# A change to a kernel

A Trainium2 kernel in raw Bass. Each change is traced through the code before it is run; then its result is given, and at the end why.

## The inputs

From the reference program:

~~~python
D_MODEL = 1024
BATCH = 1
SEQ = 256
DEPTH = 1
DEC_BATCH = 8
DEC_SEQ = 1
PAST_LEN = 2048
PAGE_SIZE = 128
GDN_HEADS = 4
GDN_DK = 128
GDN_DV = 128
CONV_WIDTH = 4
GDN_CHUNK = 64
MLA_HEADS = 4
MLA_NOPE = 128
MLA_ROPE = 64
MLA_V = 128
MLA_Q_RANK = 384
MLA_KV_RANK = 256
ROPE_THETA = 10000.0
Q_BLOCK = 128
MLA_SCALE = (MLA_NOPE + MLA_ROPE) ** -0.5
MEM_TOKENS = 256
X_HEADS = 4
X_HEAD_DIM = D_MODEL // X_HEADS
N_EXPERTS = 32
TOP_K = 4
D_FF = D_MODEL
SWIGLU_LIMIT = 7.0
SWIGLU_ALPHA = 1.702
NORM_EPS = 1e-6
GDN_QK_W = GDN_HEADS * GDN_DK
GDN_V_W = GDN_HEADS * GDN_DV
CONV_CH = 2 * GDN_QK_W + GDN_V_W
MLA_OUT_W = MLA_HEADS * MLA_V
MIX_WIDTH = GDN_V_W + MLA_OUT_W
IN_SPLITS = (CONV_CH, GDN_V_W, GDN_HEADS, GDN_HEADS, MLA_Q_RANK, MLA_KV_RANK, MLA_ROPE)
IN_COLS = CONV_CH + GDN_V_W + 2 * GDN_HEADS + MLA_Q_RANK + MLA_KV_RANK + MLA_ROPE
kernel_name = 'hybrid_gdn_mla_xmem_moe_step'
~~~

The reference program's inputs, by name, type and shape:

~~~text
x_prompt: float32 [1, 256, 1024]
x_sample: float32 [8, 1, 1024]
state_gdn: float32 [1, 8, 4, 128, 128]
state_conv: float32 [1, 8, 3, 1536]
cache_latent: float32 [160, 1, 128, 256]
cache_krope: float32 [160, 1, 128, 64]
page_table: int32 [8, 16]
cache_mem_k: float32 [1, 8, 256, 4, 256]
cache_mem_v: float32 [1, 8, 256, 4, 256]
mem_prompt: float32 [1, 256, 1024]
norm_mix: float32 [1, 1024]
w_in: float32 [1, 1024, 2760]
conv_w: float32 [1, 4, 1536]
a_log: float32 [1, 4]
dt_bias: float32 [1, 4]
gdn_norm: float32 [1, 128]
q_norm: float32 [1, 384]
w_uq: float32 [1, 384, 4, 192]
kv_norm: float32 [1, 256]
w_uk: float32 [1, 256, 4, 128]
w_uv: float32 [1, 256, 4, 128]
w_out: float32 [1, 1024, 1024]
norm_x: float32 [1, 1024]
mem_norm: float32 [1, 1024]
w_xq: float32 [1, 1024, 1024]
w_xk: float32 [1, 1024, 1024]
w_xv: float32 [1, 1024, 1024]
w_xo: float32 [1, 1024, 1024]
norm_ffn: float32 [1, 1024]
w_router: float32 [1, 1024, 32]
b_router: float32 [1, 32]
w_e1: float32 [1, 32, 1024, 2048]
b_e1: float32 [1, 32, 2048]
w_e2: float32 [1, 32, 1024, 1024]
b_e2: float32 [1, 32, 1024]
norm_final: float32 [1024]
~~~

## The kernel

This version passes the check below. Parts that the changes do not touch are left out, as marked.

~~~python
import numpy as np
import concourse.bass as bass
from concourse import mybir
F32 = mybir.dt.float32
BF16 = mybir.dt.bfloat16
I32 = mybir.dt.int32
ALU = mybir.AluOpType
ACT = mybir.ActivationFunctionType
AX = mybir.AxisListType.X
P = 128
D = 1024
KD = D // P
SEQ, DEC = 256, 8
TOK = SEQ + DEC
NT = 3
ROWS = (P, P, DEC)
H = 4
CHUNK = 64
CONV = 1536
CB = CONV // P
# ... lines 21 to 30 left out
MEM = 256
# ... lines 32 to 36 left out
C_ID, C_ONE, C_TRI, C_BLK, C_LVL = 0, 128, 256, 384, 512
# ... lines 38 to 51 left out
V_CONV, V_MIX, V_MEM, V_X, V_FFN, V_Q, V_GDN, V_ALL = 0, 48, 56, 64, 72, 80, 83, 84
# ... lines 53 to 83 left out
        self.sem, self.n = sem, 0
    def link(self, eng, ins):
        self.n += 1
        ins.then_inc(self.sem, 1)
        eng.wait_ge(self.sem, self.n)
class Arena:
    def __init__(self, tensor, at):
        self.tensor, self.at = tensor, at
    def take(self, shape, dt=F32):
        n = int(np.prod(shape[1:])) * (2 if dt is BF16 else 4) // 4
        ap = self.tensor[0:shape[0], self.at:self.at + n]
        self.at += n
        assert self.at <= self.tensor.shape[1], self.at
        if dt is not F32:
            ap = ap.bitcast(dt)
        if len(shape) > 2:
            names = "abcd"[:len(shape) - 1]
            ap = ap.rearrange(f"p ({' '.join(names)}) -> p {' '.join(names)}", **{k: n for k, n in zip(names, shape[1:])})
        return ap
def rep(ap, shape):
    return ap.unsqueeze(len(ap.shape)).broadcast_to(shape)
def rep1(ap, shape):
    return ap.unsqueeze(1).broadcast_to(shape)
def cols(t):
    return slice(t * P, t * P + ROWS[t])
def build(nc, x_prompt, x_sample, state_gdn, state_conv, cache_latent, cache_krope, page_table,
# ... lines 110 to 115 left out
    def sem(name, lasting=False):
        s = nc.alloc_semaphore(name)
        if not lasting:
            recent.append(s)
        return s
# ... lines 121 to 127 left out
    vec = keep("vec", [P, V_ALL])
    res = keep("res", [P, NT, D])
    xnT = keep("xnT", [P, KD, TOK])
    arena = keep("arena", [P, ARENA])
    small = keep("small", [P, 64])
    ps = nc.alloc_psum_tensor("ps", [P, 8, 512], F32)
    def c_(at, n=P, rows=P):
        return cst[0:rows, at:at + n]
    ident = c_(C_ID)
    dve_chain, act_chain, pool_chain = (Chain(sem(n, True)) for n in ("dve_steps", "act_steps", "pool_steps"))
    stored = sem("outputs_stored", True)
    n_stored = [0]
    def store(eng, dst, src):
# ... lines 141 to 146 stand in the diff
    x_factors, row_made, row_moved = sem("input_factors"), sem("factor_row_made"), sem("factor_row_moved")
    w_in_loaded = [sem(f"w_in{k}_loaded") for k in range(KD)]
# ... lines 149 to 151 left out
    def norm_steps(tag, src, tiles, gain_at, ready, ready_at, at, dst=None, kept=None, banks=range(8)):
        squared, varied, rooted, scaled = (sem(f"{tag}_{n}") for n in ("squared", "varied", "rooted", "scaled"))
        turned, emptied = sem(f"{tag}_turned"), sem(f"{tag}_emptied")
# ... lines 155 to 159 left out
        def squares(act):
            act.wait_ge(ready, ready_at)
            for t in tiles:
                act_chain.link(act, nc.scalar.activation(junk[0:ROWS[t], :], src[0:ROWS[t], t, :], ACT.Square,
                                                        accum_out=small[0:ROWS[t], t:t + 1]))
            nc.scalar.copy(small[:, 3:4], small[:, 3:4]).then_inc(squared, 1)
            act.wait_ge(varied, 1)
            nc.scalar.activation(small[:, 4:4 + n], small[:, 4:4 + n], ACT.Sqrt).then_inc(rooted, 1)
# ... lines 168 to 172 left out
        def scale(dve, i):
            t, place = tiles[i], i % 2 if kept is None else i
            if i >= 2 and kept is None:
                dve.wait_ge(turned, 2 * (i - 1))
            nc.vector.tensor_scalar(xs[0:ROWS[t], place, :], src[0:ROWS[t], t, :], small[0:ROWS[t], 8 + t:9 + t], None, ALU.mult).then_inc(scaled, 1)
        def turn(pe, i):
            r, place = ROWS[tiles[i]], i % 2 if kept is None else i
            pe.wait_ge(scaled, i + 1)
            for j in range(2):
# ... lines 182 to 186 left out
                last.then_inc(turned, 1)
        def take_out(dve, i):
            r = ROWS[tiles[i]]
            for j in range(2):
                dve.wait_ge(turned, 2 * i + j + 1)
                nc.vector.tensor_tensor(dst[:, 4 * j:4 * j + 4, cols(tiles[i])],
                                        ps[:, banks[(2 * i + j) % nb], :].rearrange("p (k n) -> p k n", k=4)[:, :, 0:r],
                                        rep(vec[:, gain_at + 4 * j:gain_at + 4 * j + 4], [P, 4, r]), ALU.mult).then_inc(emptied, 1)
        return squares, factors, scale, turn, take_out, emptied
    def normed_transposed(tag, src, tiles, *rest_of, **named):
        squares, factors, scale, turn, take_out, _ = norm_steps(tag, src, tiles, *rest_of, **named)
# ... lines 198 to 214 left out
    qkv = heads.take([P, CB, TOK])
# ... lines 216 to 222 left out
    AT_SIG = heads.at
    sig = heads.take([P, CB, TOK])
# ... lines 225 to 230 stand in the diff
    st = keepers.take([P, DEC * H, P])
    otok = keepers.take([P, NT, H, P])
    S = keepers.take([P, H, P])
    gsb = keepers.take([P, 104])
    eg = keepers.take([P, 104])
    gw = keepers.take([P, 8, NT * H])
# ... lines 237 to 275 left out
    rk = keepers.take([P, NT, 2 * H])
# ... lines 277 to 297 left out
    qk_ready, v_ready = sem("conv_qk_ready"), sem("conv_v_ready")
# ... lines 299 to 311 left out
    ap = {n: sem("att_" + n) for n in ("scored", "max", "exp", "probs", "turned", "pt_ready", "out")}
# ... lines 313 to 325 left out
    for _ in range(2):
# ... lines 327 to 334 left out
    def load_sequence(pool, b):
        for slots, rows in ((lat_slots, lat_rows), (kr_slots, kr_rows)):
            pool.indirect_dma_start(slots[b % NSLOT].rearrange("p i n -> p (i n)"), None, rows,
# ... lines 338 to 340 left out
    G_CUM, G_TOT, G_CH, G_SMP, G_BSMP, G_LEFT = 0, 8, 16, 32, 64, 96
    slots = Arena(arena, AT_SLOTS)
# ... lines 343 to 351 stand in the diff
    g1 = {n: sem("gdn_" + n) for n in (
        "squared", "summed", "added", "rooted", "inverted", "neg_abs", "exp", "plus1", "ln", "gates", "sums", "sums_read",
        "exp_sums", "rows_exp", "rows_made", "rows_off", "row_min", "dec_exp", "betas", "betas_read", "turned", "turned_read",
        "products")}
    with nc.Block() as block:
        @block.sync
        def _(sp):
# ... lines 359 to 383 left out
            sp.wait_ge(stored, n_stored[0])
# ... lines 385 to 388 left out
            load_sequence(pool, 0)
# ... lines 390 to 397 stand in the diff
                    for k in range(4):
                        last = pe.transpose(ps[:, 2 * t + j, k * P:(k + 1) * P], res[:, t, (4 * j + k) * P:(4 * j + k + 1) * P], ident)
                    last.then_inc(x_turned, 1)
# ... lines 401 to 403 left out
            last.then_inc(x_turned, 1)
            pe.wait_ge(x_moved, 5)
            for k in range(KD):
                pe.wait_ge(w_in_loaded[k], 16)
                for c in range(FIRST):
                    last = pe.matmul(ps[:, c, 0:TOK], win[:, k, c * P:(c + 1) * P], xnT[:, k, :],
# ... lines 410 to 415 stand in the diff
                    for t in range(NT):
                        r = ROWS[t]
                        last = pe.matmul(ps[:, 7, cols(t)], small[0:r, 8 + t:9 + t].broadcast_to([r, P]), c_(C_ID, r, r), start=True, stop=True)
# ... lines 419 to 541 left out
            for h in range(H):
# ... lines 543 to 549 left out
                last.then_inc(ap["scored"], 1)
# ... lines 551 to 570 left out
            for h in range(H):
                pe.wait_ge(ap["probs"], h + 1)
                if h == 2:
# ... lines 574 to 576 left out
                    pe.matmul(ps[0:DEC, 3, 0:DEC * H], krT[:, SEQ:TOK], qrp[:, 0, :, 0:H], start=False, stop=True).then_inc(ml["snew"], 1)
# ... lines 578 to 581 left out
                last.then_inc(ap["turned"], 1)
            for h in range(H):
                pe.wait_ge(ap["pt_ready"], h + 1)
# ... lines 585 to 587 left out
                pe.matmul(ps[:, bank, P:SEQ], vtok[:, 1, h * P:(h + 1) * P], pT[:, h, SEQ:384], start=False, stop=True).then_inc(ap["out"], 1)
        @block.vector
        def _(dve):
            link = lambda ins: dve_chain.link(dve, ins)
            link(nc.vector.memset(small[:, :], 0.0))
# ... lines 593 to 601 stand in the diff
                    nc.vector.tensor_tensor(xnT[:, 4 * j:4 * j + 4, cols(t)], ps[:, 2 * t + j, :].rearrange("p (k n) -> p k n", k=4),
                                            rep(vec[:, V_MIX + 4 * j:V_MIX + 4 * j + 4], [P, 4, P]), ALU.mult).then_inc(x_moved, 1)
            dve.wait_ge(x_turned, 5)
            nc.vector.tensor_tensor(xnT[:, :, SEQ:TOK], ps[:, 4, 0:KD * DEC].rearrange("p (k n) -> p k n", k=KD),
                                    rep(vec[:, V_MIX:V_MIX + KD], [P, KD, DEC]), ALU.mult).then_inc(x_moved, 1)
            dve.wait_ge(x_rooted, 1)
            nc.vector.reciprocal(small[:, 8:8 + NT], small[:, 4:4 + NT]).then_inc(x_factors, 1)
# ... lines 609 to 614 stand in the diff
            dve.wait_ge(hist_turned, 1)
            nc.vector.tensor_copy(cs[:, :, :, 0:3], ps[:, 7, 0:CB * 24].rearrange("p (c b j) -> p c b j", c=CB, j=3)).then_inc(hist_moved, 1)
            for c in range(CB):
                dve.wait_ge(conv_proj, c + 1)
                nc.vector.tensor_tensor(cs[:, c, :, 3], ps[:, c % FIRST, SEQ:TOK], row[:, SEQ:TOK], ALU.mult)
# ... lines 620 to 641 left out
            nc.vector.tensor_tensor(qkv[:, 0:2 * H, :], qkv[:, 0:2 * H, :], sig[:, 0:2 * H, :], ALU.mult).then_inc(qk_ready, 1)
            nc.vector.tensor_tensor(qkv[:, 2 * H:CB, :], qkv[:, 2 * H:CB, :], sig[:, 2 * H:CB, :], ALU.mult).then_inc(v_ready, 1)
            dve.wait_ge(v_ready, 1)
# ... lines 645 to 740 left out
            for t in range(2):
                dve.wait_ge(g1["betas"], t + 1)
                nc.vector.tensor_tensor(LT[:, t], decT[:, t], ps[:, (6, 3)[t], :].rearrange("p (h n) -> p h n", h=H), ALU.mult).then_inc(g1["betas_read"], 1)
            for t in range(2):
                dve.wait_ge(g1["turned"], t + 1)
# ... lines 746 to 748 left out
                nc.vector.tensor_tensor(vb[:, t], vt, rep(gw[:, 7, 4 * t:4 * t + 4], [P, H, P]), ALU.mult).then_inc(g1["turned_read"], 1)
# ... lines 750 to 752 left out
            def negative_max(h):
                dve.wait_ge(ap["scored"], h + 1)
                for a in (0, SEQ):
                    nc.vector.tensor_tensor(sc[:, h, a:a + P], ps[:, SC_BANKS[h], a:a + P], c_(C_CAUS), ALU.add)
                link(nc.vector.tensor_copy(sc[:, h, P:SEQ], ps[:, SC_BANKS[h], P:SEQ]))
                m = mx[:, 2 * h:2 * h + 2]
                nc.vector.tensor_reduce(m[:, 0:1], sc[:, h, 0:P], AX, ALU.max)
                link(nc.vector.tensor_reduce(m[:, 1:2], sc[:, h, P:384], AX, ALU.max))
                nc.vector.tensor_scalar(m, m, -MLA_SCALE, None, ALU.mult).then_inc(ap["max"], 1)
            def scaled(h):
                dve.wait_ge(ap["exp"], h + 1)
# ... lines 764 to 766 left out
                nc.vector.tensor_scalar(sc[:, h, P:384], sc[:, h, P:384], total[:, 1:2], None, ALU.mult).then_inc(ap["probs"], 1)
# ... lines 768 to 777 left out
            nc.vector.tensor_tensor(snew, ps[0:DEC, 3, 0:DEC * H].rearrange("p (b h) -> p b h", b=DEC), rep(c_(C_ID, DEC, DEC), [DEC, DEC, H]), ALU.mult).then_inc(ml["snew_read"], 1)
# ... lines 779 to 789 stand in the diff
            act.dma_start(vrow[V_CONV:V_MIX, :], conv_w[0].rearrange("j (c p) -> (j c) p", p=P)).then_inc(vec_loaded, 16)
# ... lines 791 to 816 left out
            nc.scalar.activation(sig, qkv[:, :, :], ACT.Sigmoid).then_inc(sig_done, 1)
# ... lines 818 to 820 left out
            nc.scalar.activation(sq[:, :, :], qkv[:, 0:2 * H, :], ACT.Square).then_inc(g1["squared"], 1)
# ... lines 822 to 828 left out
            nc.scalar.activation(rk, rk, ACT.Sqrt).then_inc(g1["rooted"], 1)
# ... lines 830 to 860 left out
            def exps(h):
                act.wait_ge(ap["max"], h + 1)
                for i, (a, b) in enumerate(((0, P), (P, 384))):
                    n = 2 * h + i
                    last = nc.scalar.activation(sc[:, h, a:b], sc[:, h, a:b], ACT.Exp, bias=mx[:, n:n + 1], scale=MLA_SCALE,
                                                accum_out=small[:, 38 + n:39 + n])
                last.then_inc(ap["exp"], 1)
# ... lines 868 to 884 left out
    def sampled_pe(pe, k):
# ... lines 886 to 899 left out
        def score():
            sb, sm_ = (k - 1) // 4, (k - 1) % 4
            pe.wait_ge(sa["even_moved"], 2 * k)
            pe.wait_ge(sa["odd_moved"], 2 * k)
            if sm_ == 0 and sb > 0:
                pe.wait_ge(sa["exp"], sb)
            for j in range(3):
                for i in range(4):
                    keys = KT[:, (k - 1) % 2, i // 2, :]
                    a = (0, P, 2 * P)[j] if i % 2 == 0 else (3 * P, 4 * P, 2 * P)[j]
                    lhs = qlp[:, j, sb, :] if j < 2 else qrp[:, i % 2, sb, :]
                    last = pe.matmul(ps[32 * i:32 * i + 32, 7, sm_ * P:(sm_ + 1) * P], lhs, keys[:, a:a + P],
                                     start=(j == 0), stop=(j == 2), tile_position=(0, 32 * i))
            last.then_inc(sa["scored"], 1)
# ... lines 914 to 951 left out
    def sampled_act(act, k):
        b, m = k // 4, k % 4
        def even(p):
            act.wait_ge(sa["even_turned"], 2 * k + p + 1)
            if k >= 2:
                act.wait_ge(sa["scored"], k - 1)
# ... lines 958 to 960 left out
        if b > 0 and m == 1:
# ... lines 962 to 964 left out
            nc.scalar.activation(Pb[:, :], ps[:, 7, :], ACT.Exp, bias=nmax[:, b - 1:b], scale=MLA_SCALE,
                                 accum_out=lsum[:, b - 1:b]).then_inc(sa["exp"], 1)
# ... lines 967 to 988 left out
        return range(k, k + PER_HEAD)
# ... lines 990 to 1007 stand in the diff
                nc.vector.tensor_copy(X[:, t], ps[:, 2 + t, :].rearrange("p (h n) -> p h n", h=H)).then_inc(x_ready, 1)
            for m in range(1, LEVELS):
                if m + 1 < LEVELS:
                    for t in range(2):
                        dve.wait_ge(y_made, 2 * (m - 1) + t + 1)
                        nc.vector.tensor_tensor(CT[:, t], LT[:, t], level(m + 1), ALU.mult).then_inc(c_ready, 1)
                for k in level_steps(m, False):
                    sampled_dve(dve, k)
                for t in range(2):
                    dve.wait_ge(z_made, 2 * (m - 1) + t + 1)
                    if m + 1 < LEVELS:
                        nc.vector.tensor_tensor(X[:, t], X[:, t], ps[:, t, :].rearrange("p (h n) -> p h n", h=H), ALU.subtract)
# ... lines 1020 to 1025 stand in the diff
                nc.vector.tensor_copy(wT[:, t], ps[:, 2 + t, :].rearrange("p (h n) -> p h n", h=H))
        @block.scalar
# ... lines 1028 to 1044 left out
            for k in range(STEP_SCAN):
                sampled_pool(pool, k)
# ... lines 1047 to 1053 stand in the diff
            for m in range(1, LEVELS):
                for t in range(2):
                    if m > 1:
                        pe.wait_ge(c_ready, 2 * (m - 2) + t + 1)
                    pe.wait_ge(x_ready, 2 * (m - 1) + t + 1)
# ... lines 1059 to 1072 left out
            for t in range(2):
                pe.wait_ge(x_ready, 2 * (LEVELS - 1) + t + 1)
                for h in range(H):
                    pe.matmul(ps[:, t, h * P:(h + 1) * P], XT[:, t, h, :], vb[:, t, h, :], start=True, stop=True)
# ... lines 1077 to 1083 stand in the diff
            for k in range(STEP_SCAN, STEP_HEAD):
                sampled_act(act, k)
# ... lines 1086 to 1090 left out
        def _(dve):
            for i in range(NC):
                t, r = i // 2, CHUNK * (i % 2)
                rows = slice(r, r + CHUNK)
                if i == 0:
                    nc.vector.tensor_copy(vnew[rows, t], u[rows, t]).then_inc(v_ready, 1)
                else:
                    dve.wait_ge(seen, i)
                    nc.vector.tensor_tensor(vnew[rows, t], u[rows, t], ps[rows, 0, :].rearrange("p (h n) -> p h n", h=H), ALU.subtract).then_inc(v_ready, 1)
                for k in chunk_steps(i, 0):
                    sampled_dve(dve, k)
                dve.wait_ge(add_made, i + 1)
                for h in range(H):
                    made = ps[:, 1, h * P:(h + 1) * P]
                    a = G_CH + 2 * (4 * t + h) + i % 2
                    if i == 0:
                        last = nc.vector.tensor_copy(S[:, h, :], made)
                    else:
                        last = nc.vector.scalar_tensor_tensor(S[:, h, :], S[:, h, :], eg[:, a:a + 1], made, ALU.mult, ALU.add)
# ... lines 1110 to 1121 stand in the diff
                t, r = i // 2, CHUNK * (i % 2)
                rows = slice(r, r + CHUNK)
                if i > 0:
                    pe.wait_ge(s_ready, i)
# ... lines 1126 to 1146 stand in the diff
    wk, wv, wout, wxq, wxo = (weight(at) for at in (AT_WK, AT_WV, AT_WOUT, AT_WXQ, AT_WXO))
    memt = Arena(arena, AT_MEMT).take([P, 2, D])
    mem_loaded, wk_loaded, wv_loaded, wout_loaded, wxq_loaded, wxo_loaded = (
        sem(n, True) for n in ("mem_loaded", "wk_loaded", "wv_loaded", "wout_loaded", "wxq_loaded", "wxo_loaded"))
    def load_w_out(sp, half):
        k = slice(4 * half, 4 * half + 4)
        sp.dma_start(wout[:, k], w_out[0, 512 * half:512 * (half + 1)].rearrange("(k p) n -> p k n", p=P)).then_inc(wout_loaded, 16)
    gn = {n: sem("gnorm_" + n) for n in ("sig", "var", "root", "ready", "turned")}
# ... lines 1155 to 1161 stand in the diff
            for half in range(2):
                load_w_out(sp, half)
            store(sp, gdn_prompt[0, 0].rearrange("h k v -> k h v"), S[:, :, :])
# ... lines 1165 to 1167 left out
            sp.wait_ge(sm["updated"], H)
            store(sp, gdn_sample[0].rearrange("b h k v -> k (b h) v"), st[:, :, :])
        @block.scalar
        def _(act):
            sampled_act(act, STEP_HEAD)
            act.wait_ge(sm["seen"], 1)
# ... lines 1174 to 1183 left out
            for k in range(STEP_HEAD, STEPS):
                sampled_pool(pool, k)
# ... lines 1186 to 1196 stand in the diff
            dve.wait_ge(sm["seen"], 1)
            s_k, s_q, k_t, v_t = ps[:, 0, 0:P], ps[:, 0, P:2 * P], ps[:, 1, 0:P], ps[:, 1, P:2 * P]
# ... lines 1199 to 1208 left out
            last.then_inc(sm["read"], 1)
            sampled_dve(dve, STEP_HEAD + 1)
            z = rest[:, :, Z0:Z0 + H * P]
            for h in range(H):
                if h == 1:
                    dve.wait_ge(sm["read"], 1)
# ... lines 1215 to 1221 left out
                dve.wait_ge(sm["outer"], h + 1)
# ... lines 1223 to 1226 left out
                last.then_inc(sm["updated"], 1)
                for k in head_steps(h):
                    sampled_dve(dve, k)
                if h == 2:
                    dve.wait_ge(gn["root"], 1)
                    link(nc.vector.reciprocal(gw[:, 1, :], gw[:, 1, :]))
                    nc.vector.tensor_tensor(o3, o3, rep(gw[:, 1, :], [P, NT * H, P]), ALU.mult).then_inc(gn["ready"], 1)
            for t in range(NT):
                dve.wait_ge(gn["turned"], t + 1)
                nc.vector.tensor_scalar(yT[:, 0:H, cols(t)], ps[:, t, :].rearrange("p (h n) -> p h n", h=H)[:, :, 0:ROWS[t]],
# ... lines 1237 to 1243 stand in the diff
            for h in range(H):
                pe.matmul(ps[32 * h:32 * h + DEC, 0, 2 * P:2 * P + 1], qk[:, h, :], c_(C_ONE, 1), start=True, stop=True, tile_position=(0, 32 * h))
            pe.wait_ge(state_loaded, 16)
            for padded, a in ((kz, 0), (qz, P)):
# ... lines 1248 to 1251 left out
            last.then_inc(sm["seen"], 1)
            sampled_pe(pe, STEP_HEAD)
            sampled_pe(pe, STEP_HEAD + 1)
            pe.wait_ge(sm["read"], 1)
            for h in range(H):
                if h >= 2:
                    pe.wait_ge(sm["updated"], h - 1)
                rows = slice(32 * h, 32 * h + DEC)
                for j in range(2):
                    last = pe.matmul(ps[:, 2 * (h % 2) + j, :], krow[rows, :], delta[rows, 4 * j:4 * j + 4, :], start=True, stop=True, tile_position=(32 * h, 0))
                last.then_inc(sm["outer"], 1)
# ... lines 1263 to 1265 left out
            for t in range(NT):
                pe.wait_ge(sm["updated"], 3 if t < 2 else 4)
# ... lines 1268 to 1270 left out
                last.then_inc(gn["turned"], 1)
    clear_semaphores()
    jn = {n: sem("join_" + n) for n in ("turned", "max", "exp", "coef", "coef_turned", "ready", "summed", "out_ready", "out", "y")}
# ... lines 1274 to 1311 left out
        link = lambda ins: dve_chain.link(dve, ins)
# ... lines 1313 to 1381 left out
    def load_cross_weights(sp):
# ... lines 1383 to 1386 left out
        sp.dma_start(wv, w_xv[0].rearrange("(k p) n -> p k n", p=P)).then_inc(wv_loaded, 16)
        sp.wait_ge(stored, states_stored)
        sp.dma_start(wxq, w_xq[0].rearrange("(k p) n -> p k n", p=P)).then_inc(wxq_loaded, 16)
    memT = Arena(arena, AT_WXO).take([P, KD, MEM])
    squares, factors, scale, turn, take_out, _ = norm_steps("mem", memt, (0, 1), V_MEM, mem_loaded, 16, AT_WXO + KD * MEM, dst=memT, banks=(5, 6))
# ... lines 1392 to 1414 left out
    mk = Arena(arena, AT_QX).take([P, 2, D])
    mkT = Arena(arena, AT_MKT).take([P, KD, MEM])
    mv = Arena(arena, AT_MV).take([P, 2, D])
    qxT = Arena(arena, AT_QX).take([P, KD, TOK])
    oxT = xnT
    G = 4
    Kx = Arena(arena, AT_WK).take([P, G, 2, D])
    Vx = Arena(arena, AT_WV).take([P, G, 2, D])
    kx_loaded = [sem(f"xkey{b}_loaded", True) for b in range(G)]
    vx_loaded = sem("xvalue_loaded", True)
    squares, factors, scale, turn, take_out, x_emptied = norm_steps("x", res, (0, 1, 2), V_X, x_loaded, 32, AT_WOUT, banks=(6, 7))
    keys_stored = [0]
    RING = 12
    AT_RING = (AT_MEMT, AT_WOUT, AT_MV, AT_MKT, *(AT_WK + 2048 * i for i in range(4)), *(AT_WV + 2048 * i for i in range(4)))
    ring = [arena[:, at:at + 2048] for at in AT_RING]
    full = [sem(f"ring{s}_full", True) for s in range(RING)]
    free = [sem(f"ring{s}_free", True) for s in range(RING)]
    FILLS = 24
    def fill(sp, n, e):
# ... lines 1434 to 1438 left out
        else:
            k = 2 * ((n - 16) // 2)
            src = w_e2[0, bass.ds(e + x, 1), k * P:(k + 2) * P, :].rearrange("a (k p) n -> p (a k) n", p=P)
            sp.dma_start(ring[s].rearrange("p (k n) -> p k n", k=2), src).then_inc(full[s], 16)
    after_wxq = Arena(arena, AT_WXQ)
    scx = after_wxq.take([P, 8, MEM])
# ... lines 1445 to 1451 stand in the diff
        def _(sp):
            fill(sp, 0, 0)
            sp.wait_ge(kv_moved, 4)
            store(sp, memk_prompt[0, 0].rearrange("(t p) h n -> p t (h n)", p=P), mk)
            keys_stored[0] = n_stored[0]
            for b in range(G):
                sp.dma_start(Kx[:, b], cache_mem_k[0, b].rearrange("(s p) h n -> p s (h n)", p=P)).then_inc(kx_loaded[b], 16)
            sp.wait_ge(kv_moved, 8)
            store(sp, memv_prompt[0, 0].rearrange("(t p) h n -> p t (h n)", p=P), mv)
# ... lines 1461 to 1463 left out
        def _(pe):
            def memory_part(i):
                t, n = PARTS[i]
                w = wk if i < 4 else wv
# ... lines 1468 to 1473 stand in the diff
                    for s in range(2):
# ... lines 1475 to 1494 stand in the diff
                            for t in range(2):
# ... lines 1496 to 1538 stand in the diff
            def part_out(i):
                t, n = PARTS[i]
                dve.wait_ge(kv_made, i + 1)
                nc.vector.tensor_copy((mk if i < 4 else mv)[:, t, n * 512:(n + 1) * 512], ps[:, i % 4, :]).then_inc(kv_moved, 1)
            def negative_max(h):
                dve.wait_ge(cx["scored"], h + 1)
                m = small[:, 30 + 2 * h:32 + 2 * h]
                link(nc.vector.tensor_reduce(m, ps[:, 4 + h, :].rearrange("p (q n) -> p q n", q=2), AX, ALU.max))
                nc.vector.tensor_scalar(m, m, -X_SCALE, None, ALU.mult).then_inc(cx["max"], 1)
            def probs_out(h):
                dve.wait_ge(cx["turned"], h + 1)
# ... lines 1550 to 1556 stand in the diff
                if i < NT:
                    take_out(dve, i)
# ... lines 1559 to 1583 stand in the diff
                                          "pt_ready", "out", "o_moved_act", "o_moved_dve", "o_turned", "o_done")}
    XPARTS = 3
    MAXR = -(-TOK // SLOTS)
# ... lines 1587 to 1615 left out
    after_wxq = Arena(arena, AT_WXQ)
# ... lines 1617 to 1664 left out
    with nc.Block() as block:
# ... lines 1666 to 1714 left out
        def _(pe):
# ... lines 1716 to 1794 left out
            def score(n):
                pe.wait_ge(sx["moved_act"], 2 * n + 2)
                pe.wait_ge(sx["moved_dve"], 2 * n + 2)
                for j in range(2):
                    for h in range(H):
                        last = pe.matmul(ps[32 * h:32 * h + 32, 4, 0:MEM], qpad[:, 2 * h + j, n, :], KTx[:, n % 2, 2 * h + j, :],
                                         start=(n == 0 and j == 0), stop=(n == DEC - 1 and j == 1), tile_position=(0, 32 * h))
                last.then_inc(sx["scored"], 1)
# ... lines 1803 to 1958 left out
        def _(act):
# ... lines 1960 to 1969 left out
            def squares(t, half=None):
                a, b = (0, D) if half is None else (512 * half, 512 * (half + 1))
                at = 3 if half == 0 else t
                return nc.scalar.activation(junk[t][0:ROWS[t], a:b], res[0:ROWS[t], t, a:b], ACT.Square, accum_out=stat[0:ROWS[t], at:at + 1])
# ... lines 1974 to 2060 left out
            def squares(t, a, b, at):
                act_chain.link(act, nc.scalar.activation(glu[0:ROWS[t], a:b], res[0:ROWS[t], t, a:b], ACT.Square, accum_out=small[0:ROWS[t], at:at + 1]))
# ... lines 2063 to 2169 left out
            nc.vector.tensor_scalar(pS[:, :], pS[:, :], small[:, 48:49], None, ALU.mult).then_inc(sx["probs"], 1)
# ... lines 2171 to 2173 left out
            nc.vector.tensor_copy(pST.rearrange("p s b h -> p s h b"), ps[:, 5, 0:2 * P].rearrange("p (s h b) -> p s h b", s=2, h=H)[:, :, :, 0:16]).then_inc(sx["pt_ready"], 1)
# ... lines 2175 to 2363 left out
~~~

## The check

Each version is built for the chip and then run in the instruction-level simulator with its race detector on. The run must end, and the outputs must be finite and agree with the reference within bounds. A version can fail by a data race, a semaphore race, a deadlock, NaN or inf, wrong values, a read of memory that it has not written, or a refusal by the build. The simulator fills memory that was never written with NaN and refuses most reads of bytes that still belong to an earlier tile.

## Change 1, to the kernel above

~~~diff
--- before.py
+++ after.py
@@ -141,6 +141,7 @@
         n_stored[0] += 16
         eng.dma_start(dst, src).then_inc(stored, 16)
     const_loaded, ident_loaded, x_loaded, vec_loaded = sem("const_loaded"), sem("ident_loaded"), sem("x_loaded", True), sem("vec_loaded")
+    gain_loaded, gain_turned = sem("gain_loaded"), sem("gain_turned")
     vec_turned, vec_moved, small_cleared = sem("vec_turned"), sem("vec_moved"), sem("small_cleared")
     tile_loaded = [sem(f"x_tile{t}_loaded") for t in range(NT)]
     x_turned, x_moved, x_rooted = sem("input_turned"), sem("input_moved"), sem("input_rooted")
@@ -225,6 +226,7 @@
     row = heads.take([P, TOK])
     junk_x = Arena(arena, AT_SIG).take([P, D])
     vrow = Arena(arena, AT_SIG + D).take([V_ALL, P])
+    gain_row = Arena(arena, AT_SIG + D + P).take([KD, P])
     yT = xnT
     AT_SLOTS = 2 * CACHED
     keepers = Arena(arena, AT_STATES)
@@ -343,9 +345,11 @@
     decT, X, CT, qTe, iT, kd, LT, kbe, vb, XT = (slots.take([P, 2, H, P]) for _ in range(10))
     Y, u, vnew, wT = decT, decT, X, CT
     for_sample = Arena(arena, AT_SLOTS)
-    kz, qz = (for_sample.take([P, H, DEC, DEC]) for _ in range(2))
-    qk = for_sample.take([P, H, DEC])
+    kz, qz = (keepers.take([P, H, DEC, DEC]) for _ in range(2))
+    qk = keepers.take([P, H, DEC])
     delta = for_sample.take([P, DEC, P])
+    def level(m):
+        return rep1(c_(C_LVL + m * P), [P, H, P])
     g, beta = gw[:, 6, :].rearrange("p (t h) -> p t h", h=H), gw[:, 7, :].rearrange("p (t h) -> p t h", h=H)
     state_loaded = sem("state_loaded", True)
     decay_loaded = sem("decay_loaded")
@@ -390,8 +394,8 @@
         @block.tensor
         def _(pe):
             pe.wait_ge(ident_loaded, 16)
-            pe.wait_ge(vec_loaded, 7 * 16)
-            pe.transpose(ps[:, 7, 0:V_ALL], vrow[:, :], c_(C_ID, V_ALL, V_ALL)).then_inc(vec_turned, 1)
+            pe.wait_ge(gain_loaded, 16)
+            pe.transpose(ps[:, 5, 0:KD], gain_row[:, :], c_(C_ID, KD, KD)).then_inc(gain_turned, 1)
             for t in range(2):
                 pe.wait_ge(tile_loaded[t], 16)
                 for j in range(2):
@@ -410,6 +414,9 @@
                                      start=(k == 0), stop=(k == KD - 1))
                     if k == KD - 1:
                         last.then_inc(conv_proj, 1)
+                if k == 1:
+                    pe.wait_ge(vec_loaded, 7 * 16)
+                    pe.transpose(ps[:, 7, 0:V_ALL], vrow[:, :], c_(C_ID, V_ALL, V_ALL)).then_inc(vec_turned, 1)
                 if k == 2:
                     pe.wait_ge(vec_moved, 1)
                     pe.wait_ge(x_factors, 1)
@@ -593,9 +600,8 @@
             nc.vector.memset(small[:, 48:49], EPS).then_inc(small_cleared, 1)
             nc.vector.memset(rest[:, 2, :], 0.0).then_inc(rest_cleared, 1)
             nc.vector.memset(cp[:, :, 0:TAPS - 1], 0.0)
-            dve.wait_ge(vec_turned, 1)
-            nc.vector.tensor_copy(vec[:, :], ps[:, 7, 0:V_ALL]).then_inc(vec_moved, 1)
-            dve.wait_ge(vec_moved, 1)
+            dve.wait_ge(gain_turned, 1)
+            link(nc.vector.tensor_copy(vec[:, V_MIX:V_MIX + KD], ps[:, 5, 0:KD]))
             for t in range(2):
                 for j in range(2):
                     dve.wait_ge(x_turned, 2 * t + j + 1)
@@ -609,6 +615,8 @@
             dve.wait_ge(x_factors, 1)
             for j in range(4):
                 nc.vector.tensor_copy(small[32 * j:32 * j + DEC, 11:12], small[0:DEC, 10:11])
+            dve.wait_ge(vec_turned, 1)
+            nc.vector.tensor_copy(vec[:, :], ps[:, 7, 0:V_ALL]).then_inc(vec_moved, 1)
             dve.wait_ge(row_made, 1)
             nc.vector.tensor_copy(row, ps[:, 7, 0:TOK]).then_inc(row_moved, 1)
             dve.wait_ge(row_moved, 1)
@@ -779,11 +787,14 @@
             for t in range(2):
                 dve.wait_ge(g1["products"], t + 1)
                 kk, qk = (ps[:, bank, :].rearrange("p (h n) -> p h n", h=H) for bank in KV_BANKS[t])
-                nc.vector.tensor_tensor(LT[:, t], LT[:, t], kk, ALU.mult)
+                link(nc.vector.tensor_tensor(LT[:, t], LT[:, t], kk, ALU.mult))
                 nc.vector.tensor_tensor(iT[:, t], decT[:, t], qk, ALU.mult)
+                link(nc.vector.tensor_tensor(CT[:, t], LT[:, t], level(0), ALU.mult))
+                nc.vector.tensor_tensor(XT[:, t], rep1(ident, [P, H, P]), CT[:, t], ALU.subtract)
         @block.scalar
         def _(act):
             act.dma_start(cst[:, 0:P], const_f32[:, 0:P]).then_inc(ident_loaded, 16)
+            act.dma_start(gain_row[:, :], norm_mix[0].rearrange("(k p) -> k p", p=P)).then_inc(gain_loaded, 16)
             for at, v, n in ((V_MIX, norm_mix, KD), (V_MEM, mem_norm, KD), (V_X, norm_x, KD),
                              (V_FFN, norm_ffn, KD), (V_Q, q_norm, 3), (V_GDN, gdn_norm, 1)):
                 act.dma_start(vrow[at:at + n, :], v[0].rearrange("(k p) -> k p", p=P)).then_inc(vec_loaded, 16)
@@ -990,18 +1001,12 @@
     def chunk_steps(i, second):
         k = STEP_SCAN + PER_CHUNK * (2 * i + second)
         return range(k, k + PER_CHUNK)
-    x0, x_turned, x_ready = sem("inv_first"), sem("inv_turned"), sem("inv_x_ready")
+    x_turned, x_ready = sem("inv_turned"), sem("inv_x_ready")
     c_ready, y_made, y_moved, z_made = sem("inv_c_ready"), sem("inv_y_made"), sem("inv_y_moved"), sem("inv_z_made")
     uw_made = sem("uw_made")
     with nc.Block() as block:
-        def level(m):
-            return rep1(c_(C_LVL + m * P), [P, H, P])
         @block.vector
         def _(dve):
-            link = lambda ins: dve_chain.link(dve, ins)
-            for t in range(2):
-                link(nc.vector.tensor_tensor(CT[:, t], LT[:, t], level(0), ALU.mult))
-                nc.vector.tensor_tensor(XT[:, t], rep1(ident, [P, H, P]), CT[:, t], ALU.subtract).then_inc(x0, 1)
             for t in range(2):
                 dve_chain.link(dve, nc.vector.tensor_tensor(CT[:, t], LT[:, t], level(1), ALU.mult))
                 dve.wait_ge(x_turned, t + 1)
@@ -1020,6 +1025,11 @@
                     nc.vector.tensor_tensor(XT[:, t], XT[:, t], ps[:, 2 + t, :].rearrange("p (h n) -> p h n", h=H), ALU.subtract).then_inc(x_ready, 1)
                 for k in level_steps(m, True):
                     sampled_dve(dve, k)
+            q_s, k_s = (qkv[:, i * H:(i + 1) * H, SEQ:TOK] for i in range(2))
+            for padded, x in ((kz, k_s), (qz, q_s)):
+                dve_chain.link(dve, nc.vector.memset(padded, 0.0))
+                nc.vector.tensor_copy(padded.rearrange("p h b n -> p h (b n)")[:, :, 0:DEC * DEC:DEC + 1], x)
+            nc.vector.tensor_tensor(qk, q_s, k_s, ALU.mult)
             for t in range(2):
                 dve.wait_ge(uw_made, t + 1)
                 nc.vector.tensor_copy(u[:, t], ps[:, t, :].rearrange("p (h n) -> p h n", h=H))
@@ -1047,7 +1057,6 @@
         @block.tensor
         def _(pe):
             for t in range(2):
-                pe.wait_ge(x0, t + 1)
                 for h in range(H):
                     last = pe.transpose(ps[:, 2 + t, h * P:(h + 1) * P], XT[:, t, h, :], ident)
                 last.then_inc(x_turned, 1)
@@ -1077,7 +1086,7 @@
                     last = pe.matmul(ps[:, 2 + t, h * P:(h + 1) * P], kbe[:, t, h, :], XT[:, t, h, :], start=True, stop=True)
                 last.then_inc(uw_made, 1)
     NC = SEQ // CHUNK
-    seen, v_ready, add_made, s_ready, o_made = (sem(n) for n in ("scan_seen", "scan_v_ready", "scan_add_made", "scan_s_ready", "scan_o_made"))
+    seen, v_ready, add_made, s_ready = (sem(n) for n in ("scan_seen", "scan_v_ready", "scan_add_made", "scan_s_ready"))
     with nc.Block() as block:
         @block.scalar
         def _(act):
@@ -1110,12 +1119,6 @@
                 last.then_inc(s_ready, 1)
                 for k in chunk_steps(i, 1):
                     sampled_dve(dve, k)
-            for t in range(2):
-                dve.wait_ge(o_made, t + 1)
-                dve_chain.link(dve, nc.vector.tensor_copy(otok[:, t], ps[:, t, :].rearrange("p (h n) -> p h n", h=H)))
-                rows = slice(CHUNK if t == 0 else 0, P)
-                dve_chain.link(dve, nc.vector.tensor_tensor(otok[rows, t], otok[rows, t], ps[rows, 2 + t, :].rearrange("p (h n) -> p h n", h=H), ALU.add))
-                nc.vector.tensor_tensor(otok[:, t], otok[:, t], rep(rk[:, t, 0:H], [P, H, P]), ALU.mult)
         @block.tensor
         def _(pe):
             for i in range(NC):
@@ -1126,21 +1129,19 @@
                     for h in range(H):
                         last = pe.matmul(ps[rows, 0, h * P:(h + 1) * P], wT[:, t, h, rows], S[:, h, :], start=True, stop=True)
                     last.then_inc(seen, 1)
-                    for h in range(H):
-                        pe.matmul(ps[rows, 2 + t, h * P:(h + 1) * P], qTe[:, t, h, rows], S[:, h, :], start=True, stop=True)
                 for k in chunk_steps(i, 0):
                     sampled_pe(pe, k)
                 pe.wait_ge(v_ready, i + 1)
+                for h in range(H):
+                    out = ps[rows, 2 + t, h * P:(h + 1) * P]
+                    if i > 0:
+                        pe.matmul(out, qTe[:, t, h, rows], S[:, h, :], start=True, stop=False)
+                    pe.matmul(out, iT[rows, t, h, rows], vnew[rows, t, h, :], start=(i == 0), stop=True)
                 for h in range(H):
                     last = pe.matmul(ps[:, 1, h * P:(h + 1) * P], kd[rows, t, h, :], vnew[rows, t, h, :], start=True, stop=True)
                 last.then_inc(add_made, 1)
                 for k in chunk_steps(i, 1):
                     sampled_pe(pe, k)
-            pe.wait_ge(s_ready, NC)
-            for t in range(2):
-                for h in range(H):
-                    last = pe.matmul(ps[:, t, h * P:(h + 1) * P], iT[:, t, h, :], vnew[:, t, h, :], start=True, stop=True)
-                last.then_inc(o_made, 1)
     AT_WK, AT_MEMT, AT_MV, AT_WOUT, AT_WV, AT_WXQ, AT_WXO = 0, 8192, 10240, 12288, 20480, 28672, 36864
     AT_QX, AT_MKT = AT_WOUT + 3 * D, AT_WOUT + 3 * D + KD * TOK
     weight = lambda at: Arena(arena, at).take([P, KD, D])
@@ -1155,7 +1156,7 @@
     place = Arena(arena, AT_HEADS)
     osq, sig = place.take([P, NT * H, P]), place.take([P, NT, H * P])
     o3 = otok[:, :, :, :].rearrange("p t h n -> p (t h) n")
-    sm = {n: sem("smp_" + n) for n in ("padded", "seen", "read", "outer", "updated")}
+    sm = {n: sem("smp_" + n) for n in ("seen", "read", "outer", "updated")}
     with nc.Block() as block:
         @block.sync
         def _(sp):
@@ -1186,11 +1187,8 @@
         @block.vector
         def _(dve):
             link = lambda ins: dve_chain.link(dve, ins)
-            q_s, k_s = (qkv[:, i * H:(i + 1) * H, SEQ:TOK] for i in range(2))
-            for padded, x in ((kz, k_s), (qz, q_s)):
-                link(nc.vector.memset(padded, 0.0))
-                nc.vector.tensor_copy(padded.rearrange("p h b n -> p h (b n)")[:, :, 0:DEC * DEC:DEC + 1], x)
-            nc.vector.tensor_tensor(qk, q_s, k_s, ALU.mult).then_inc(sm["padded"], 1)
+            for t in range(2):
+                nc.vector.tensor_tensor(otok[:, t], ps[:, 2 + t, :].rearrange("p (h n) -> p h n", h=H), rep(rk[:, t, 0:H], [P, H, P]), ALU.mult)
             nc.vector.memset(otok[:, 2], 0.0)
             link(nc.vector.tensor_scalar(decay_row[:, 1:2], decay_row[:, 0:1], -1.0, None, ALU.mult))
             sampled_dve(dve, STEP_HEAD)
@@ -1237,7 +1235,6 @@
                                         vec[:, V_GDN:V_GDN + 1], None, ALU.mult)
         @block.tensor
         def _(pe):
-            pe.wait_ge(sm["padded"], 1)
             for i, a in ((1, 0), (2, P)):
                 for h in range(H):
                     pe.matmul(ps[32 * h:32 * h + DEC, 1, a:a + P], qkv[:, i * H + h, SEQ:TOK], ident, start=True, stop=True, tile_position=(0, 32 * h))
@@ -1445,7 +1442,7 @@
     pTx = after_wxq.take([P, H, 2, SEQ])
     X_SCALE = XD ** -0.5
     kv_made, kv_moved, mk_turned, mkT_ready = sem("kv_made"), sem("kv_moved"), sem("mk_turned"), sem("mkT_ready")
-    PARTS = ((0, 0), (0, 1), (1, 0), (1, 1), (0, 0), (1, 0), (0, 1), (1, 1))
+    PARTS = 2 * ((0, 0), (0, 1), (1, 0), (1, 1))
     cx = {n: sem("cross_" + n) for n in ("q_made", "q_moved", "scored", "max", "exp", "probs", "turned", "pt_ready", "out", "out_moved")}
     with nc.Block() as block:
         @block.sync
@@ -1468,6 +1465,19 @@
                 for k in range(KD):
                     last = pe.matmul(ps[:, i % 4, :], memT[:, k, cols(t)], w[:, k, n * 512:(n + 1) * 512], start=(k == 0), stop=(k == KD - 1))
                 last.then_inc(kv_made, 1)
+            def query(c):
+                if c >= 4:
+                    pe.wait_ge(cx["q_moved"], c - 3)
+                for k in range(KD):
+                    last = pe.matmul(ps[:, c % 4, 0:TOK], wxq[:, k, c * P:(c + 1) * P], xnT[:, k, :], start=(k == 0), stop=(k == KD - 1))
+                last.then_inc(cx["q_made"], 1)
+            def score(h):
+                pe.wait_ge(mkT_ready, h + 1)
+                pe.wait_ge(cx["q_moved"], 2 * h + 2)
+                for q in range(2):
+                    for k in range(2):
+                        last = pe.matmul(ps[:, 4 + h, q * MEM:(q + 1) * MEM], qxT[:, 2 * h + k, q * P:(q + 1) * P], mkT[:, 2 * h + k, :], start=(k == 0), stop=(k == 1))
+                last.then_inc(cx["scored"], 1)
             def probs_turned(h):
                 pe.wait_ge(cx["probs"], h + 1)
                 for q in range(2):
@@ -1475,20 +1485,20 @@
                         last = pe.transpose(ps[:, 4 + h, s * SEQ + q * P:s * SEQ + (q + 1) * P], scx[:, 2 * h + q, s * P:(s + 1) * P], ident)
                 last.then_inc(cx["turned"], 1)
             pe.wait_ge(wk_loaded, 16)
-            for i in range(4):
+            for i in range(8):
+                if i == 4:
+                    pe.wait_ge(wv_loaded, 16)
+                if i >= 4:
+                    pe.wait_ge(kv_moved, i - 3)
                 memory_part(i)
                 if i < NT:
                     turn(pe, i)
             pe.wait_ge(wxq_loaded, 16)
             pe.wait_ge(x_emptied, 2 * NT)
-            for c in range(KD):
+            for c in range(6):
                 if c < 4:
-                    pe.wait_ge(kv_moved, c + 1)
-                else:
-                    pe.wait_ge(cx["q_moved"], c - 3)
-                for k in range(KD):
-                    last = pe.matmul(ps[:, c % 4, 0:TOK], wxq[:, k, c * P:(c + 1) * P], xnT[:, k, :], start=(k == 0), stop=(k == KD - 1))
-                last.then_inc(cx["q_made"], 1)
+                    pe.wait_ge(kv_moved, c + 5)
+                query(c)
                 if c == 3:
                     for j in range(4):
                         for k in range(2):
@@ -1496,43 +1506,43 @@
                                 b = 2 * j + k
                                 last = pe.transpose(ps[:, 4 + j, (2 * k + t) * P:(2 * k + t + 1) * P], mk[:, t, b * P:(b + 1) * P], ident)
                         last.then_inc(mk_turned, 1)
+            for h in range(3):
+                score(h)
+            query(6)
+            query(7)
+            score(3)
+            for h in range(3):
+                probs_turned(h)
             pe.wait_ge(cx["q_moved"], KD)
-            for h in range(H):
-                pe.wait_ge(mkT_ready, h + 1)
-                for q in range(2):
-                    for k in range(2):
-                        last = pe.matmul(ps[:, 4 + h, q * MEM:(q + 1) * MEM], qxT[:, 2 * h + k, q * P:(q + 1) * P], mkT[:, 2 * h + k, :], start=(k == 0), stop=(k == 1))
-                last.then_inc(cx["scored"], 1)
-            pe.wait_ge(wv_loaded, 16)
-            memory_part(4)
-            probs_turned(0)
-            probs_turned(1)
-            memory_part(5)
-            probs_turned(2)
-            probs_turned(3)
-            memory_part(6)
-            memory_part(7)
             for k in range(KD):
-                pe.wait_ge(cx["pt_ready"], H)
-                pe.wait_ge(kv_moved, 6 if k < 4 else 8)
+                if k == 4:
+                    probs_turned(3)
+                pe.wait_ge(cx["pt_ready"], k // 2 + 1)
                 for s in range(2):
-                    last = pe.matmul(ps[:, 4 + k if k < 4 else k - 4, 0:SEQ], mv[:, s, k * P:(k + 1) * P], pTx[:, k // 2, s, :], start=(s == 0), stop=(s == 1))
+                    last = pe.matmul(ps[:, k, 0:SEQ], mv[:, s, k * P:(k + 1) * P], pTx[:, k // 2, s, :], start=(s == 0), stop=(s == 1))
                 last.then_inc(cx["out"], 1)
         @block.scalar
         def _(act):
-            squares(act)
-            act.wait_ge(stored, keys_stored[0])
-            for c in range(KD):
+            def query_out(c):
                 act.wait_ge(cx["q_made"], c + 1)
                 if c == 0:
                     act.wait_ge(mk_turned, 4)
                 nc.scalar.copy(qxT[:, c, :], ps[:, c % 4, 0:TOK]).then_inc(cx["q_moved"], 1)
-            for h in range(H):
+            def exps(h):
                 act.wait_ge(cx["max"], h + 1)
                 for i in (2 * h, 2 * h + 1):
                     last = nc.scalar.activation(scx[:, i, :], ps[:, 4 + h, (i % 2) * MEM:(i % 2 + 1) * MEM], ACT.Exp,
                                                 bias=small[:, 30 + i:31 + i], scale=X_SCALE, accum_out=small[:, 38 + i:39 + i])
                 last.then_inc(cx["exp"], 1)
+            squares(act)
+            act.wait_ge(stored, keys_stored[0])
+            for c in range(6):
+                query_out(c)
+            for h in range(3):
+                exps(h)
+            query_out(6)
+            query_out(7)
+            exps(3)
         @block.vector
         def _(dve):
             link = lambda ins: dve_chain.link(dve, ins)
@@ -1550,7 +1560,7 @@
                 nc.vector.tensor_copy(pTx[:, h, :, :].rearrange("p s n -> p (s n)"), ps[:, 4 + h, :]).then_inc(cx["pt_ready"], 1)
             factors(dve)
             scale(dve, 0)
-            for i in range(4):
+            for i in range(8):
                 if i < NT - 1:
                     scale(dve, i + 1)
                 part_out(i)
@@ -1559,25 +1569,30 @@
             for j in range(4):
                 dve.wait_ge(mk_turned, j + 1)
                 nc.vector.tensor_copy(mkT[:, 2 * j:2 * j + 2, :].rearrange("p k n -> p (k n)"), ps[:, 4 + j, :]).then_inc(mkT_ready, 1)
-            negative_max(0)
-            for h in range(H):
-                if h + 1 < H:
-                    negative_max(h + 1)
+            def probs(h):
                 dve.wait_ge(cx["exp"], h + 1)
                 total = small[:, 38 + 2 * h:40 + 2 * h]
                 link(nc.vector.reciprocal(total, total))
                 nc.vector.tensor_tensor(scx[:, 2 * h:2 * h + 2, :], scx[:, 2 * h:2 * h + 2, :], rep(total, [P, 2, MEM]), ALU.mult).then_inc(cx["probs"], 1)
-            part_out(4)
+            def out_moved(k):
+                dve.wait_ge(cx["out"], k + 1)
+                nc.vector.tensor_copy(oxT[:, k, 0:SEQ], ps[:, k, 0:SEQ]).then_inc(cx["out_moved"], 1)
+            negative_max(0)
+            negative_max(1)
+            probs(0)
+            negative_max(2)
+            probs(1)
+            probs(2)
+            negative_max(3)
             probs_out(0)
             probs_out(1)
-            part_out(5)
+            probs(3)
             probs_out(2)
+            for k in range(4):
+                out_moved(k)
             probs_out(3)
-            part_out(6)
-            part_out(7)
-            for k in range(KD):
-                dve.wait_ge(cx["out"], k + 1)
-                nc.vector.tensor_copy(oxT[:, k, 0:SEQ], ps[:, 4 + k if k < 4 else k - 4, 0:SEQ]).then_inc(cx["out_moved"], 1)
+            for k in range(4, KD):
+                out_moved(k)
     clear_semaphores()
     memory_stored = n_stored[0]
     sx = {n: sem("scross_" + n) for n in ("cleared", "q_ready", "turned", "moved_act", "moved_dve", "scored", "max", "exp", "probs", "p_turned",
~~~

### Trace

1. Hunks in order.
   - New semaphores `gain_loaded`, `gain_turned`.
   - New `gain_row` [8,128] at AT_SIG+D+P.
   - `kz`, `qz`, `qk` move from `for_sample` to `keepers`; `level` moves up.
   - PE first turns `gain_row` into bank 5; the `vrow` turn into bank 7 moves to k == 1. DVE copies the gains first and all of `vec` later.
   - CT/XT initialisation moves to the end of the first block; `x0` goes.
   - The sample padding moves into the inversion block; `sm["padded"]` goes.
   - Scan: the iT products join banks 2 and 3; `o_made` goes; otok is made in the next block.
   - Cross block: PARTS reordered, all eight memory parts first, then queries 0-5, scores 0-2, queries 6-7, score 3, and the matching ACT and DVE orders.

2. Gains. `gain_row` covers AT_SIG+1152 to AT_SIG+1280, past `vrow` (1024 to 1152) and inside `sig` (12*264 = 3168 words). It is written by the ACT DMA, 16 on `gain_loaded`, and PE waits for 16. Bank 5 is not among the input turns' banks (2t+j = 0..3, and 4). DVE waits `gain_turned`, copies, and the `link` waits for completion before the V_MIX reads. Conv matmuls may reach bank 5 only after `x_moved` 5, which follows that copy. Closed.

3. Can the moved `vec` turn deadlock? PE passes `x_moved` 5, does k = 0 and 1, waits `vec_loaded` 112 (six vectors plus conv_w, seven DMAs of 16), and turns into bank 7. DVE reaches `vec_turned` after `x_factors`, which needs `x_rooted`, an ACT result. At k == 2 PE waits `vec_moved`, then writes the row to bank 7. No cycle appears in the printed lines; ACT's waits before `x_rooted` are left out.

4. CT and XT in the first block: LT is linked before `level(0)` reads it, and CT is linked before XT reads it. The PE turn of XT comes in the next Block with no wait. The last copies of `wT` already cross a block the same way, unsignalled, which shows that the block's end is relied on as a barrier. Whether another buffer overlays CT or XT in the first block is in left-out lines.

5. `kz`/`qz`/`qk` add 256+256+32 = 544 words to `keepers`; its end is not printed. `delta` now covers AT_SLOTS to +1024, inside the former 1568 words. The memset is linked before the diagonal copy, and `_` there does not rebind `qk`. PE reads them two blocks later. The removed `padded` wait guarded only these writes; PE's first writes go to banks 0 and 1 while DVE reads 2 and 3. Closed except for the unseen extent.

6. Scan. i = 0: rows 0:64, bank 2, iT alone with start=True. i = 1: rows 64:128, qTe with start=True, then iT with start=False. i = 3: bank 3, rows 64:128. Each h finishes its pair before the next h sets start, so the clearing of has_written bits over bank and quadrants, which the Trainium skill's PSUM page describes, harms no open group. Is a diagonal 64x64 block of iT enough? The old sum added qTe S for later chunks, so a nonzero cross-chunk part in iT would have been counted twice; block-diagonal is consistent. The `v_ready` wait i+1 covers vnew. PE's outer products reach banks 2 and 3 only after `sm["read"]`, which follows the otok reads on the in-order DVE.

7. Memory parts. For i = 4..7 PE waits `kv_moved` i-3 before reusing bank i%4, and DVE's loop calls `part_out(0..7)`. Kx overwrites wk after `kv_moved` 4, when parts 0-3 have finished. mv takes 10240 to 12288, apart from mk at 15360. Queries 0-3 wait `kv_moved` 5..8. Closed.

8. Late banks: output k = 0..3 waits `pt_ready` 1,1,2,2; k = 4 first calls `probs_turned(3)`, then waits 3; k = 6 and 7 wait 4. DVE does `probs_out(2)`, out 0-3, `probs_out(3)`, out 4-7. Both orders match, with no cycle. Bank 4 is released by `probs_out(0)` before k = 4 writes it.

9. SBUF under the new query order: do scores overlay live weights? `wxq` is `[P, KD, D]` at AT_WXQ = 28672, so `wxq[:, k, c*128:...]` starts at 28672+1024k+128c. `scx = after_wxq.take([P, 8, MEM])` starts at the same 28672, with row i at 28672+256i; `pTx` follows at 30720. The old PE issued every query, then waited `q_moved` KD before any score, so `scx` was written only after the last read of `wxq`. The new order drops that.

10. By hand: `exps(0)` writes i = 0, 1, words 0-511 of wxq k = 0, which are columns of c = 0..3, already used. `exps(1)` writes i = 2, 3, words 512-1023: columns of c = 4..7 at k = 0. `exps(2)` writes words 1024-1535: k = 1, c = 0..3, used. `exps(3)` follows `query_out(7)`, so it is safe. The remaining conflict is `exps(1)`, row i = 3 (words 768-1023), against `query(6)` reading words 768-895 and `query(7)` reading 896-1023.

11. Does anything order these? `exps(1)` waits `cx["max"]` 2, set by `negative_max(1)` after `cx["scored"]` 2, set by `score(1)`. PE issues `score(1)`, `score(2)`, `query(6)`, `query(7)`, so the signal is raised before both queries. ACT performs `exps(0..2)` before `query_out(6)`, so its own order gives no protection. `query(6)` waits only `q_moved` 3 and `query(7)` only 4, both long met. DVE's `probs(1)` rewrites the same row, also before any wait on those queries. The writes and the reads are therefore unordered; the Trainium skill's overview page says unsynchronised access to the same memory by different engines is a real hazard.

12. `pTx` overlays k = 2, 3, but `probs_turned` is issued after `query(7)` and PE matmuls complete in order, so `probs_out` comes after the reads.

13. Weighing: the certain fault is ACT's write of `scx` row 3 over `wxq` columns that queries 6 and 7 still read. It holds on every schedule as a missing edge, and the race detector should meet it before the output comparison. Wrong q values could follow if timing lets the write land first, but rank second. The unseen overlays of steps 4 and 5 are only possible. The forecast is a data race.

Verdict before the run: it fails with a data race (chance of passing: 5 in 100).

### Result

The version failed with a semaphore race.

~~~text
SemaphoreRace: Activation (I-4010) waits for semaphore $103 outputs_stored >= 160, which can be met by SP (I-3725) (incremented it to 160) and also by SP (I-3731) (incremented it to 176): on hardware the wait may pass after either.
~~~

## Trying a fix

ACT's I-4010 is `act.wait_ge(stored, keys_stored[0])`, a wait for 160. SP's store of `mk` raises `stored` to 160 and its store of `mv` to 176. The `mv` store waits only `kv_moved` 8. Formerly parts 4 to 7 followed the queries, whose `q_moved` ACT gives after I-4010; the new `for i in range(8)` puts all parts first, so `mv` can add to the count while `mk` is still being read. The 176 increment must follow the 160 increments or the wait. An SP wait before the `mv` store supplies the first without moving the parts back. Steps 10 and 11 also stand: `exps(1)` overwrites `wxq` columns of queries 6 and 7, so ACT must take both query outputs before it.

~~~diff
--- before.py
+++ after.py
@@ -1455,4 +1455,5 @@
                 sp.dma_start(Kx[:, b], cache_mem_k[0, b].rearrange("(s p) h n -> p s (h n)", p=P)).then_inc(kx_loaded[b], 16)
             sp.wait_ge(kv_moved, 8)
+            sp.wait_ge(stored, keys_stored[0])
             store(sp, memv_prompt[0, 0].rearrange("(t p) h n -> p t (h n)", p=P), mv)
             sp.dma_start(Vx, cache_mem_v[0, 0:G].rearrange("b (s p) h n -> p b s (h n)", p=P)).then_inc(vx_loaded, 16)
@@ -1539,9 +1540,9 @@
             for c in range(6):
                 query_out(c)
-            for h in range(3):
-                exps(h)
+            exps(0)
             query_out(6)
             query_out(7)
-            exps(3)
+            for h in range(1, H):
+                exps(h)
         @block.vector
         def _(dve):
~~~

SP issues the `mv` store only after the full 160, so 176 follows every increment that I-4010 counts. `exps(1)` now follows `q_made` 8, hence the last read of `wxq`; `exps(0)` touches only columns of queries 0 to 3. Queries 6 and 7 need no later exponential, and `probs(0)` still finds `exp` 1, so no cycle arises. The remaining risk is a race that the first message hid, likely in left-out overlays. Chance of passing: 77 in 100.

The patched version passed the check.

The run confirms that the patched version, not run on a chip, passes; neither hunk was tested alone. The SP wait cures the reported race but gives up overlap of the `mk` and `mv` stores. The ACT order closes the `wxq` overlap. "ACT must take both query outputs before it" is too strong: a wait for `q_made` 8 would do. `exps(2)`, rows 4 and 5, needed no such delay.

## Why change 1 failed

The deciding rule is the one the Trainium skill's DMA page gives: two DMAs in flight on one semaphore can pass a wait before the first has landed, because each engine adds its own 1.

`mk` and `qxT` both start at `AT_QX`, and waiting for `mk_turned` does not order the store's read, so a chip could store damaged keys in `memk_prompt` (not run). Before the change `pe.wait_ge(cx["q_moved"], KD)` stood ahead of `memory_part(4)`.

The trace in hindsight. Step 7 went wrong. It checked `kv_moved`, the banks and the buffer ranges for the reordered parts, then wrote "Closed" without following `kv_moved` 8 to its other waiter, SP's `memv_prompt` store. Nor did it visit `act.wait_ge(stored, keys_stored[0])`, a line that the diff moves. On SP it followed only the `Kx` loads, although the printed block puts both stores on `stored`.

Step 13 therefore ranked the wrong fault first: ACT meets the semaphore wait before any `exps`.

Step 4 gave a wrong ground for the block's end as a barrier. PE reads `wT` only after `pe.wait_ge(s_ready, i)`, and DVE raises `s_ready` after its `wT` copies, so `wT` does not cross the block in the same way as `XT`. The fault did not lie there: the patched version, which still turns `XT` with no wait, passed.

The overlap in steps 9 to 11 recounts correctly, and in the failing version no wait separates the writes from the reads. No run reported it. The patched version orders `exps(1)` after both query outputs, so its pass does not show what the overlap alone would have done.

To carry over. When work that feeds a DMA is moved earlier, find every wait on the semaphore that the DMA raises. Check that each increment that such a wait does not count is still ordered after the wait, or after all the increments that the wait counts.
